# A change to a kernel

A Trainium2 kernel in Tile for eight cores. Each change is traced through the code before it is run; then its result is given, and at the end why.

## The inputs

From the reference program:

~~~python
D_MODEL = 1024
BATCH = 1
SEQ = 512
DEPTH = 2
DIFF_HEADS = 4
DIFF_HD = 64
DIFF_W = DIFF_HEADS * 2 * DIFF_HD
MLA_HEADS = 8
MLA_NOPE = 64
MLA_ROPE = 32
MLA_V = 64
MLA_QK = MLA_NOPE + MLA_ROPE
Q_LORA = 256
KV_LORA = 128
MLA_W = MLA_HEADS * MLA_V
ROPE_THETA = 10000.0
CONV_W = 512
CONV_K = 3
N_BRANCH = 3
PEER_HEADS = 8
N_KEYS = 128
N_EXPERTS = N_KEYS * N_KEYS
PEER_DQ = 256
PEER_DK = PEER_DQ // 2
K_SUB = 16
PEER_TOPK = 16
PEER_CHUNK = 128
PLE_DIM = 256
BLOCK_Q = 128
NORM_EPS = 1e-6
NEG_INF = -1e30
IN_SPLITS = (DIFF_W, DIFF_W, DIFF_W, Q_LORA, KV_LORA, MLA_ROPE, CONV_W, CONV_W, CONV_W, N_BRANCH * D_MODEL)
D_IN = 3 * DIFF_W + Q_LORA + KV_LORA + MLA_ROPE + 3 * CONV_W + N_BRANCH * D_MODEL
kernel_name = "hybrid_diffattn_mla_shortconv_peer"
~~~

The reference program's inputs, by name, type and shape, before any split over the cores:

~~~text
x: bfloat16 [1, 512, 1024]
p: bfloat16 [2, 1, 512, 256]
g_mix: bfloat16 [2, 1024]
w_in: bfloat16 [2, 1024, 6560]
g_diff_q: bfloat16 [2, 64]
g_diff_k: bfloat16 [2, 64]
lam_q1: bfloat16 [2, 64]
lam_k1: bfloat16 [2, 64]
lam_q2: bfloat16 [2, 64]
lam_k2: bfloat16 [2, 64]
g_diff_sub: bfloat16 [2, 128]
g_cq: bfloat16 [2, 256]
w_uq: bfloat16 [2, 256, 768]
g_ckv: bfloat16 [2, 128]
w_ukv: bfloat16 [2, 128, 1024]
g_mla_q: bfloat16 [2, 96]
g_mla_k: bfloat16 [2, 96]
conv_w: bfloat16 [2, 3, 512]
w_br_diff: bfloat16 [2, 512, 1024]
w_br_mla: bfloat16 [2, 512, 1024]
w_br_conv: bfloat16 [2, 512, 1024]
w_out: bfloat16 [2, 1024, 1024]
g_ffn: bfloat16 [2, 1024]
w_query: bfloat16 [2, 1024, 2048]
sub_keys: bfloat16 [2, 2, 8, 128, 128]
u_experts: bfloat16 [2, 16384, 1024]
v_experts: bfloat16 [2, 16384, 1024]
g_ple: bfloat16 [2, 1024]
w_ple_gate: bfloat16 [2, 1024, 1024]
w_ple_proj: bfloat16 [2, 256, 1024]
~~~

## The kernel

This version passes the check below. Parts that the changes do not touch are left out, as marked.

~~~python
import math
import numpy as np
import ml_dtypes
import concourse.bass as bass
from concourse import mybir
F32 = mybir.dt.float32
BF = mybir.dt.bfloat16
FH = mybir.dt.float16
I32 = mybir.dt.int32
AF = mybir.ActivationFunctionType
ALU = mybir.AluOpType
AX = mybir.AxisListType
# ... lines 13 to 17 left out
def input_shard_spec():
    m = CORES
    return {
# ... lines 21 to 23 left out
        "conv_w": (None, None, m),
# ... lines 25 to 32 left out
def _tables():
    t = {}
    t["ident"] = _bf(np.eye(128))
# ... lines 36 to 69 left out
    ob = np.zeros((128, 128), np.float32)
    ob[0:64, 0:64] = 1.0 / 64; ob[64:, 64:] = 1.0 / 64
    t["oblk"] = _bf(ob)
    sm = np.zeros((8, 3, 128), np.float32)
    sm[:, 0] = 1.0 / 1024
    sm[0:4, 1] = 1.0 / 256
    sm[4:6, 2] = 1.0 / 128
    t["sm8"] = sm
    t["iota7"] = np.broadcast_to(np.arange(128, dtype=np.int32)[None, :], (128, 128)).copy()
    t["iobf"] = _bf(np.broadcast_to(np.arange(128, dtype=np.float32)[None, :], (128, 128)))
    sm16 = np.zeros((128, 3, 128), np.float32)
    sm16[0:8] = t["sm8"]
    p = {}
    p["cb1"] = np.concatenate([t["ident"], _bf(sm16.reshape(128, 384))], axis=1)
    p["cb2"] = np.concatenate([t[k] for k in CB2], axis=1)
    p["cbias"] = t["bias"]
    p["cf"] = np.ascontiguousarray(np.concatenate([t["cs"], t["iota7"].view(np.float32)], axis=1))
    s8 = np.zeros((8, 128, 8), np.float32)
    s8[:, 0:64] = t["sel8"]
    p["csel"] = np.ascontiguousarray(np.concatenate([t["sel"], s8], axis=2))
    return p
def kernel(tc, ins, outs):
    nc = tc.nc
    V, S, P, T = nc.vector, nc.scalar, nc.gpsimd, nc.tensor
    TB = _tables()
    dr = {k: nc.inline_tensor(v, name="tb_" + k) for k, v in TB.items()}
    pid = nc.sync.partition_id()
    hid = nc.sync.snap(pid // 2) if False else pid // 2
    MM = T.matmul
    NB = [6, 5, 3]
    UB = 5
    ms_cm = tc.manual_schedule(engines={mybir.EngineType.PE, mybir.EngineType.SP}); ms_cm.__enter__()
    cp_cm = tc.sbuf_pool(name="cp", bufs=1); cp = cp_cm.__enter__()
    wp_cm = tc.sbuf_pool(name="wp", bufs=1); wp = wp_cm.__enter__()
    hp_cm = tc.sbuf_pool(name="hp", bufs=1); hp = hp_cm.__enter__()
    pp_cm = tc.psum_pool(name="pp", bufs=6); pp = pp_cm.__enter__()
    pt_cm = tc.psum_pool(name="pt", bufs=2); pt = pt_cm.__enter__()
    dq = nc.sync
    def ps(shape=(128, 512), dt=F32):
        return pp.tile(list(shape), dt, name="mm", tag="mm")
    def pst(shape=(128, 1024), dt=BF):
        return pt.tile(list(shape), dt, name="tr", tag="tr")
    def cload(key, shape, dt=BF, src=None):
        tl = cp.tile(shape, dt, name="c_" + key)
        dq.dma_start(out=tl[:], in_=src if src is not None else dr[key][:])
        return tl
    cb1 = cload("cb1", [128, 512])
    ident = cb1[:, 0:128]
    sm8 = cb1[0:8, 128:512].rearrange("p (a n) -> p a n", a=3)
    xin = wp.tile([128, 4, 128], BF, name="xin", tag="pin", bufs=1)
    dq.dma_start(out=xin[:], in_=ins["x"][0].rearrange("(a p) d -> p a d", p=128))
    gv = cp.tile([128, 3, 2], BF, name="gv")
    for i, k in enumerate(("g_mix", "g_ffn", "g_ple")):
        dq.dma_start(out=gv[:, i, :], in_=ins[k].rearrange("l p -> p l"), allow_slow_non_contiguous=True)
    gvf = cp.tile([128, 3, 2], F32, name="gvf")
    V.tensor_copy(gvf[:], gv[:])
    ones = cp.tile([128, 128], BF, name="ones")
    V.memset(ones[:], 1.0)
    eps = cp.tile([128, 1], F32, name="eps")
    V.memset(eps[:], 1e-6)
    eps96 = cp.tile([128, 1], F32, name="eps96")
# ... lines 131 to 144 stand in the diff
        wa = wp.tile([128, 8, 256], BF, name="wa")
        wqkv = wp.tile([128, 8, 3, 128], BF, name="wqkv")
        offs = (1536, 2976, 1952, 2464)
        for j in (0, 1):
            dq.dma_start(out=wa[:, :, j * 64:(j + 1) * 64], in_=win[:, :, bass.ds(pid * 64 + offs[j], 64)])
        w["wa"], w["wqkv"] = wa, wqkv
        def rest():
            for j in range(3):
                dq.dma_start(out=wqkv[:, :, j, :], in_=win[:, :, bass.ds(hid * 128 + j * 512, 128)])
            for j in (2, 3):
                dq.dma_start(out=wa[:, :, j * 64:(j + 1) * 64], in_=win[:, :, bass.ds(pid * 64 + offs[j], 64)])
        w["rest"] = rest
        return w
    def load_b0(l, w):
        wu = wp.tile([128, 4, 128], BF, name="wu")
        wkn = wp.tile([128, 2, 128], BF, name="wkn")
        wvv = wp.tile([128, 2, 64], BF, name="wvv")
        P.memset(wkn[:, :, 64:128], 0.0)
        uq = ins["w_uq"][l].rearrange("(r p) m -> p r m", p=64)
        ukv = ins["w_ukv"][l].rearrange("(r p) m -> p r m", p=64)
        for o in (0, 64):
            dq.dma_start(out=wkn[o:o + 64, :, 0:64], in_=ukv[:, :, 0:64])
            dq.dma_start(out=wu[o:o + 64, :, 0:96], in_=uq)
            dq.dma_start(out=wvv[o:o + 64, :, :], in_=ukv[:, :, 64:128])
        P.tensor_copy(wu[:, :, 96:112], wu[:, :, 80:96])
        P.tensor_copy(wu[:, :, 112:128], wu[:, :, 64:80])
        w["wu"], w["wkn"], w["wvv"] = wu, wkn, wvv
    def load_b(l, w):
        win = ins["w_in"][l].rearrange("(k p) c -> p k c", p=128)
        wg = wp.tile([128, 8, 3, 128], BF, name="wg")
        for b in range(3):
            dq.dma_start(out=wg[:, :, b, :], in_=win[:, :, bass.ds(pid * 128 + 3488 + b * 1024, 128)])
        w["wg"] = wg
    def load_c(l, w):
        wbd = wp.tile([128, 4, 128], BF, name="wbd")
        dq.dma_start(out=wbd[:], in_=ins["w_br_diff"][l].rearrange("(h p) d -> p h d", p=128))
        wbm = wp.tile([128, 4, 128], BF, name="wbm")
        dq.dma_start(out=wbm[:], in_=ins["w_br_mla"][l].rearrange("(p j) d -> p j d", j=4))
        wbc = wp.tile([128, 4, 128], BF, name="wbc")
        dq.dma_start(out=wbc[:], in_=ins["w_br_conv"][l].rearrange("(p j) d -> p j d", j=4))
        w["wbd"], w["wbm"], w["wbc"] = wbd, wbm, wbc
        wo = wp.tile([128, 8, 128], BF, name="wo")
        dq.dma_start(out=wo[:], in_=ins["w_out"][l].rearrange("(k p) d -> p k d", p=128))
        w["wo"] = wo
        wqy = wp.tile([128, 8, 256], BF, name="wqy")
        dq.dma_start(out=wqy[:], in_=ins["w_query"][l].rearrange("(k p) d -> p k d", p=128))
        w["wqy"] = wqy
        sk = wp.tile([128, 2, 128], BF, name="sk")
        dq.dma_start(out=sk[:], in_=ins["sub_keys"][l, :, 0].rearrange("a n d -> n a d"))
        w["sk"] = sk
    def load_ple(l, w):
        wpr = wp.tile([128, 2, 128], BF, name="wpr")
        dq.dma_start(out=wpr[:], in_=ins["w_ple_proj"][l].rearrange("(k p) d -> p k d", p=128))
        pin = wp.tile([128, 4, 256], BF, name="pin", tag="pin", bufs=1)
        dq.dma_start(out=pin[:], in_=ins["p"][l, 0].rearrange("(a p) f -> p a f", p=128))
        wpg = wp.tile([128, 8, 128], BF, name="wpg", tag="wpg", bufs=1)
        dq.dma_start(out=wpg[:], in_=ins["w_ple_gate"][l].rearrange("(k p) d -> p k d", p=128))
        w["wpg"], w["wpr"], w["pin"] = wpg, wpr, pin
# ... lines 203 to 228 stand in the diff
            P.tensor_tensor(lp[:, a], lqv[:, a, 0], lqv[:, a, 1], op=ALU.mult)
        ls = cp.tile([128, 2, 2], F32, name="ls")
        V.tensor_reduce(ls[:], lp[:], axis=AX.X, op=ALU.add)
        le = cp.tile([128, 2, 2], F32, name="le")
        S.activation(le[:], ls[:], AF.Exp)
        P.tensor_tensor(nlama[:], le[:, 1], le[:, 0], op=ALU.subtract)
        for l in range(2):
            P.tensor_scalar(nlama[:, l:l + 1], nlama[:, l:l + 1], -LI[l], None, op0=ALU.add)
    def load_gc():
        gc = cp.tile([64, 2, 8], BF, name="gc")
        P.memset(gc[:], 1.0)
        for l in range(2):
            dq.dma_start(out=gc[:, l, 0:4], in_=ins["g_cq"][l].rearrange("(r p) -> p r", p=64), allow_slow_non_contiguous=True)
            dq.dma_start(out=gc[:, l, 4:6], in_=ins["g_ckv"][l].rearrange("(r p) -> p r", p=64), allow_slow_non_contiguous=True)
        gcs = cp.tile([64, 2, 8], F32, name="gcs")
        P.tensor_tensor(gcs[:], gc[:], sel8.unsqueeze(1).to_broadcast([64, 2, 8]), op=ALU.mult)
        gcc = cp.tile([64, 2], F32, name="gcc")
        V.tensor_reduce(gcc[:], gcs[:], axis=AX.X, op=ALU.add)
        return gcc
    def warm(n):
        pw_ = pt.tile([128, 512], F32, name="tr", tag="tr")
        for _ in range(n):
            MM(pw_[:], lhsT=ident, rhs=cb1[:], start=True, stop=True)
    def sumsend(ap, sq, np_, nm):
        p1 = ps()
        MM(p1[0:1, :], lhsT=ones[0:np_, 0:1], rhs=sq[:], start=True, stop=True)
        ss = ap.tile([1, 2, 512], BF, name="ss_" + nm, tag="ss", bufs=1)
        S.activation(ss[:, 0], p1[0:1, :], AF.Copy)
        V.tensor_tensor(ss[:, 1], p1[0:1, :], ss[:, 0], op=ALU.subtract)
        return ss
    def summed(lhs, s8, np_):
        p2 = ps()
        for h in range(2):
            MM(p2[0:np_, :], lhsT=lhs, rhs=s8[:, h, :], start=(h == 0), stop=(h == 1))
        return p2
    def gather_norm(ap, l, which, nm, tr=False, dst=None, mid=lambda: warm(9)):
        xg = ap.tile([128, 512], FH, name="xg_" + nm, tag="b5", bufs=NB[0])
        V.tensor_scalar(xg[:], x32[:], gvf[:, which, l:l + 1], None, op0=ALU.mult)
        sq = ap.tile([128, 512], BF, name="sq_" + nm, tag="b5", bufs=NB[0])
        S.activation(sq[:], x32[:], AF.Square)
        if nm == "b":
            warm(3)
        ss = sumsend(ap, sq, 128, nm)
        XG = dst if dst is not None else hp.tile([128, 8, 512], FH, name="H")
        s8 = hp.tile([8, 2, 512], BF, name="s8a")
        with tc.collective(replica_groups=GRP, shared_outs=[XG[:], s8[:]], sems=2) as cc:
            i0 = cc.remote_dma_broadcast_einops(XG[:], xg[:], remote_sem=cc.sems[0], repeat="R p t -> S p R t")
            i1 = cc.remote_dma_broadcast_einops(s8[:], ss[:], remote_sem=cc.sems[1], repeat="R p h t -> S (R p) h t")
            cc.wait_inc(cc.sems[0], i0, acquire=[XG[:]])
            cc.wait_inc(cc.sems[1], i1, acquire=[s8[:]])
        mid()
        rb = rstd(ap, summed(sm8[:, 0, :], s8, 128)[:], 128, nm)
        if tr:
            return XG, rb, rstd_t(ap, s8, sm8[:, 0, 0:1], nm)
        return XG, rb
    def rstd(ap, p, np_, nm, cols=512, out=None, e=1e-6):
        ln = ap.tile([128, cols], F32, name="rl_" + nm, tag="f5", bufs=NB[1])
        S.activation(ln[0:np_, :], p, AF.Ln, bias=(eps if e == 1e-6 else eps96)[0:np_, :])
        r = out if out is not None else ap.tile([128, cols], F32, name="rr_" + nm, tag="r5", bufs=NB[2])
        S.activation(r[0:np_, :], ln[0:np_, :], AF.Exp, scale=-0.5)
        return r
    def rstd_t(ap, s8, col, nm):
        pt4 = ps()
        for a in range(4):
            for h in range(2):
                MM(pt4[:, a:a + 1], lhsT=s8[:, h, a * 128:(a + 1) * 128], rhs=col, start=(h == 0), stop=(h == 1))
        rt = ap.tile([128, 4], F32, name="rt_" + nm)
        S.activation(rt[:], pt4[:, 0:4], AF.Ln, bias=eps[:])
        S.activation(rt[:], rt[:], AF.Exp, scale=-0.5)
        return rt
    ust, VEs = {}, {}
    def u_load(l, e):
        if e < 16:
            ust[l, e] = wp.tile([128, 1024], BF, name="ust", bufs=UB)
            dq.dma_start(out=ust[l, e][:], in_=ins["u_experts"][l, e * 128:(e + 1) * 128, :])
    def v_load(l, e):
        if e == 0:
            VEs[l] = cp.tile([128, 16, 1024], BF, name="VE")
        dq.dma_start(out=VEs[l][:, e, :], in_=ins["v_experts"][l, e * 128:(e + 1) * 128, :])
    utp = {}
    def ut_pe(l, e):
        utp[e] = pst((128, 8, 128))
        for k in range(8):
            T.transpose(utp[e][:, k, :], ust[l, e][:, k * 128:(k + 1) * 128], ident)
        u_load(l, e + UB)
        if l == 0 and e == 0:
            load_ple(l, ws[l])
    def ut_ev(l, e, act=None):
        if act is False or (act is None and e % 2 == 0):
            V.tensor_copy(UT[:, :, e * 128:(e + 1) * 128], utp[e][:])
        else:
            S.activation(UT[:, :, e * 128:(e + 1) * 128], utp[e][:], AF.Copy)
    def ut_tiles(l, a, b):
        for e in range(a, b):
            ut_pe(l, e)
            ut_ev(l, e)
    w = load_a(0)
    ws = {0: w}
    p0 = pst()
    for a in range(4):
        T.transpose(p0[:, a * 128:(a + 1) * 128], xin[:, a, :], ident)
    V.tensor_copy(x32[:], p0[:, 0:512])
    csel = cload("csel", [128, 10], F32, src=dr["csel"][bass.ds(pid, 1)].rearrange("o p f -> (o p) f"))
    sel, sel8 = csel[:, 0:2], csel[0:64, 2:10]
    gcc = load_gc()
# ... lines 334 to 339 stand in the diff
    cs = cf[:, 0:512]
    iota7 = cf[:, 512:640].bitcast(I32)
    load_g3()
    load_b(0, w)
    lq = load_lq()
    load_c(0, w)
    TC = 4
    iob = cp.tile([128, 128, TC], BF, name="iob")
    P.tensor_copy(iob[:], iobf.unsqueeze(2).to_broadcast([128, 128, TC]))
    ekey = cp.tile([128, 200], I32, name="ekey")
    P.memset(ekey[:], 0)
    UT = cp.tile([128, 8, 2048], BF, name="UT")
    for e in range(UB):
        u_load(0, e)
    for l in range(2):
        gf, nlam = gfa[:, l, :], nlama[:, l:l + 1]
        with tc.sbuf_pool(name="pa%d" % l, bufs=1, reuse_waits="tile") as ap:
            NB[:] = [4, 8, 3]
            f5 = lambda nm, np_=128, cols=512: ap.tile([np_, cols], F32, name=nm, tag="f5", bufs=NB[1])
# ... lines 359 to 365 stand in the diff
                Hn = HA[:].rearrange("p h k (r t) -> p k r h t", r=8)
                s8n = S8A[:].rearrange("c h x (r t) -> c x r h t", r=8)
                Hk = lambda k: Hn[:, k]
                pv = lambda p: p[:].rearrange("p (r h t) -> p r h t", r=8, h=2)
                p2 = ps()
                for h in range(2):
                    MM(pv(p2), lhsT=sm8[:, 0, :], rhs=s8n[:, h], start=(h == 0), stop=(h == 1))
                r = rstd(ap, p2[:], 128, "a")
            wa, wqkv = w["wa"], w["wqkv"]
            msa = tc.manual_schedule(engines={mybir.EngineType.DVE, mybir.EngineType.Activation, mybir.EngineType.Pool}); msa.__enter__()
            def proj(lhs):
                p = ps()
                for k in range(8):
                    MM(pv(p), lhsT=lhs(k), rhs=Hk(k), start=(k == 0), stop=(k == 7))
                return p
            X = {}
            def p_A(): X["A"] = proj(lambda k: wa[:, k, 0:128])
            def p_B(lo=0, hi=8):
                if lo == 0:
                    X["B"] = ps()
                for k in range(lo, hi):
                    MM(pv(X["B"]), lhsT=wa[:, k, 128:256], rhs=Hk(k), start=(k == 0), stop=(k == 7))
            def p_q(): X["q"] = proj(lambda k: wqkv[:, k, 0, :])
            def p_k(): X["k"] = proj(lambda k: wqkv[:, k, 1, :])
            def p_v(): X["v"] = proj(lambda k: wqkv[:, k, 2, :])
            def d_vr():
                X["vt"] = c5("vt")
                V.tensor_tensor(X["vt"][:], X["v"][:], r[:], op=ALU.mult)
            def p_vt():
                X["vT"] = ps((128, 4, 128))
                for a in range(4):
                    MM(X["vT"][:, a, :], lhsT=X["vt"][:, a * 128:(a + 1) * 128], rhs=ident, start=True, stop=True)
            cu = f5("cu", 64)
            csq = c5("csq", 64, dt=BF)
            cT = c5("cT")
            g1 = gcc[:, l:l + 1]
            CT = ap.tile([128, 8, 512], FH, name="CT", tag="XG", bufs=1)
            cs8 = hp.tile([8, 2, 512], BF, name="s8a")
            def c_chain():
                V.tensor_tensor(cu[:], X["A"][0:64, :], r[0:64, :], op=ALU.mult)
                S.activation(csq[:], cu[:], AF.Square)
                V.tensor_scalar(cT[0:64, :], cu[:], g1, None, op0=ALU.mult)
                V.scalar_tensor_tensor(cT[64:128, :], cu[:], g1, cT[0:64, :], op0=ALU.mult, op1=ALU.subtract)
            def c_send():
                css = sumsend(ap, csq, 64, "c")
                with tc.collective(replica_groups=GRP, shared_outs=[CT[:], cs8[:]], sems=2) as cc:
                    i0 = cc.remote_dma_broadcast_einops(CT[:], cT[:], remote_sem=cc.sems[0], repeat="R p t -> S p R t")
                    i1 = cc.remote_dma_broadcast_einops(cs8[:], css[:], remote_sem=cc.sems[1], repeat="R p h t -> S (R p) h t")
                    cc.wait_inc(cc.sems[0], i0, acquire=[CT[:]])
                    cc.wait_inc(cc.sems[1], i1, acquire=[cs8[:]])
            cx = ap.tile([128, 512], F32, name="cx")
            kn = ap.tile([128, 512], FH, name="kn")
            vd = ap.tile([128, 4, 128], FH, name="vd")
            def d_cx():
                V.tensor_tensor(cx[64:128, :], X["A"][64:128, :], r[64:128, :], op=ALU.mult)
                P.tensor_tensor(cx[64:128, :], cx[64:128, :], r[64:128, :], op=ALU.mult)
            def d_q():
                qr = f5("qr")
                V.tensor_tensor(qr[:], X["q"][:], r[:], op=ALU.mult)
                pqv = qr[:].rearrange("p (b s t) -> p b s t", b=2, s=2)
                t1 = ap.tile([128, 2, 128], F32, name="t1", tag="f5", bufs=NB[1])
                V.tensor_scalar(t1[:], pqv[:, :, 0, :], sel[:, 0:1], None, op0=ALU.mult)
# ... lines 428 to 433 left out
            def p_n():
                qsq = X["qsq"]
                X["pn"] = ps()
# ... lines 437 to 443 left out
            def p_n2():
                ksq = X["ksq"]
                X["pn2"] = ps()
# ... lines 447 to 456 left out
            def d_v():
                S.activation(vd[:], X["vT"][:], AF.Copy)
# ... lines 459 to 462 left out
            def conv_u():
                P.memset(u[64:128, 0:2], 0.0)
                V.tensor_tensor(u[64:128, 2:514], X["B"][64:128, :], cx[64:128, :], op=ALU.mult)
            def conv_b():
                X["cbs"] = f5("cbs")
                V.tensor_tensor(X["cbs"][64:128, :], X["B"][0:64, :], r[0:64, :], op=ALU.mult)
            def conv_y():
                X["ys"] = ys = [f5("y%d" % i) for i in range(3)]
                for i in range(3):
                    P.tensor_scalar(ys[i][64:128, :], u[64:128, i:i + 512], cw[64:128, i:i + 1], None, op0=ALU.mult)
            def conv_p():
                ys = X["ys"]
                P.tensor_tensor(ys[0][64:128, :], ys[0][64:128, :], ys[1][64:128, :], op=ALU.add)
                P.tensor_tensor(ys[0][64:128, :], ys[0][64:128, :], ys[2][64:128, :], op=ALU.add)
                P.tensor_tensor(yc[64:128, :], ys[0][64:128, :], X["cbs"][64:128, :], op=ALU.mult)
# ... lines 478 to 485 left out
            def m_rk():
                P.memset(RK[64:128, :], 1.0)
                rstd(ap, summed(sm8[:, 2, 0:64], cs8, 64)[0:64, :], 64, "ckv", out=RK)
            def p_mk():
                X["mk"] = ps()
# ... lines 491 to 493 left out
            def p_mq():
                X["mq"] = ps()
                for c in range(4):
                    MM(X["mq"][:], lhsT=w["wu"][:, c, :], rhs=CT[:, c, :], start=(c == 0), stop=(c == 3))
            def p_mv():
                X["mv"] = ps((128, 4, 64))
# ... lines 500 to 508 left out
            def p_z():
                zzk = X["zzk"]
                X["pz"] = ps()
                MM(X["pz"][0:96, :], lhsT=o96[:, 0:96], rhs=zzk[:], start=True, stop=True)
# ... lines 513 to 520 left out
            def p_zq():
                zzq = X["zzq"]
                X["pzq"] = ps()
                for a in range(4):
                    MM(X["pzq"][:, a:a + 1], lhsT=zzq[:, a * 128:(a + 1) * 128], rhs=o96[:, 0:1], start=True, stop=True)
# ... lines 526 to 529 left out
            def m_rc():
                X["rc"] = rstd_t(ap, cs8, sm8[:, 1, 0:1], "cq")
            def m_rv():
                X["rv"] = rstd_t(ap, cs8, sm8[:, 2, 0:1], "cv")
            def m_k1():
                rrk = rstd(ap, X["pz"][0:96, :], 96, "mk", e=96e-6)
                kq = X["kq"] = f5("kq", 96)
                V.tensor_tensor(kq[:], X["kg"][0:96, :], rrk[0:96, :], op=ALU.mult)
            def m_k2():
                kq = X["kq"]
                S.activation(kh[:, 0, :], kq[:], AF.Copy)
                V.tensor_tensor(kh[:, 1, :], kq[:], kh[:, 0, :], op=ALU.subtract)
            def m_q():
                S.activation(qh[:, 0, :], X["qg"][0:96, :], AF.Copy)
                P.tensor_tensor(qh[:, 1, :], X["qg"][0:96, :], qh[:, 0, :], op=ALU.subtract)
            def m_fq():
                V.tensor_tensor(fq[:], X["pzq"][:, 0:4], X["rc"][:], op=ALU.mult)
                V.tensor_tensor(fq[:], fq[:], X["rc"][:], op=ALU.mult)
                S.activation(fq[:], fq[:], AF.Ln, bias=eps96[:])
                S.activation(fq[:], fq[:], AF.Exp, scale=-0.5)
            def m_f2():
                V.tensor_tensor(fq[:], fq[:], X["rc"][:], op=ALU.mult)
            def m_v():
                V.tensor_tensor(vm[:], X["mv"][:], X["rv"][:].unsqueeze(2).to_broadcast([128, 4, 64]), op=ALU.mult)
# ... lines 554 to 561 left out
            at = ap.tile([128, 6, 128], FH, name="at")
            def d_s(m):
                r0, r1 = 64 * m, 64 * m + 64
                p, ph = [pt.tile([128, 512], F32, name="tr", tag="tr") for _ in range(2)]
                MM(p[:, 0:256], lhsT=ident, rhs=bias[:, 0:256], start=True, stop=False)
                MM(p[:, 0:256], lhsT=X["qn"][r0:r1, 0:128], rhs=kn[r0:r1, 0:256], start=False, stop=True)
                MM(ph[:], lhsT=ident, rhs=bias[:, 256:768], start=True, stop=False)
                MM(ph[:], lhsT=X["qn"][r0:r1, 128:256], rhs=kn[r0:r1, :], start=False, stop=True)
                X["d", m] = (p, ph)
            def d_m(m):
                p, ph = X["d", m]
                V.tensor_reduce(nm[:, m:m + 1], p[:, 0:256], axis=AX.X, op=ALU.max, negate=True)
                V.tensor_scalar(nms[:, m:m + 1], nm[:, m:m + 1], sc, None, op0=ALU.mult)
                V.tensor_reduce(nm[:, 2 + m:3 + m], ph[:], axis=AX.X, op=ALU.max, negate=True)
                V.tensor_scalar(nms[:, 2 + m:3 + m], nm[:, 2 + m:3 + m], sc, None, op0=ALU.mult)
            def d_e(m):
                p, ph = X["d", m]
                S.activation(el[:, m, :], p[:, 0:256], AF.Exp, bias=nms[:, m:m + 1], scale=sc, accum_out=zs[:, m:m + 1])
                S.activation(eh[:, m, :], ph[:], AF.Exp, bias=nms[:, 2 + m:3 + m], scale=sc, accum_out=zs[:, 2 + m:3 + m])
            def d_dg():
# ... lines 582 to 584 left out
                for i in range(4):
                    if i % 2:
                        S.activation(dg[:, i, :], ident, AF.Copy, scale=rz[:, i:i + 1])
                    else:
                        V.tensor_scalar(dg[:, i, :], ident, rz[:, i:i + 1], None, op0=ALU.mult)
            def d_p():
                X["pa"], X["pb"] = ps((128, 4, 128)), ps((128, 4, 128))
# ... lines 592 to 597 left out
            def d_at():
                V.tensor_copy(at[:, 0:2, :], X["pa"][:, 0:2, :])
                S.activation(at[:, 2:6, :], X["pb"][:], AF.Copy)
            YD = ap.tile([128, 2, 8, 128], FH, name="YD")
            def d_o():
                po = X["po"] = ps()
# ... lines 604 to 609 left out
            def d_on():
                X["pon"] = ps()
# ... lines 612 to 628 left out
            def m_s(b):
                pm = X["m", b] = ps()
# ... lines 631 to 633 left out
                MM(pm[:, n - 128:n], lhsT=ident, rhs=mdiag, start=False, stop=True)
            def m_e(b):
# ... lines 636 to 638 left out
                S.activation(em[:, b, 0:n], pm[:, 0:n], AF.Exp, bias=mn2[:, b:b + 1], scale=fq[:, b:b + 1], accum_out=mzs[:, b:b + 1])
            def m_z(b):
                V.reciprocal(mrz[:, b:b + 1], mzs[:, b:b + 1])
                V.tensor_scalar(mdg[:, b, :], ident, mrz[:, b:b + 1], None, op0=ALU.mult)
            def m_t():
                pT = X["pT"] = [ps((128, 4, 128)) for _ in range(3)]
# ... lines 645 to 648 left out
            def m_mt():
                pT = X["pT"]
                S.activation(mt[:, 7:10, :], pT[2][:, 0:3, :], AF.Copy)
                V.tensor_copy(mt[:, 4:7, :], pT[1][:, 0:3, :])
                S.activation(mt[:, 0:4, :], pT[0][:], AF.Copy)
            YM = X["YM"] = ap.tile([128, 4, 512], FH, name="YM", tag="E4", bufs=1)
            def m_o():
                pmo = ps()
                for n_, (kb, o, nb) in enumerate(((0, 0, 4), (1, 4, 3), (2, 7, 2), (3, 9, 1))):
                    MM(pmo[0:64, kb * 128:512], lhsT=vm[:, kb, :], rhs=mt[:, o:o + nb, :], start=(n_ == 0), stop=(n_ == 3))
                ym = c5("ym", 64)
                V.tensor_copy(ym[:], pmo[0:64, :])
                X["cc"] = tc.collective(replica_groups=GRP, shared_outs=[YM[:], YD[:]], sems=2)
                cc = X["ccv"] = X["cc"].__enter__()
                X["im"] = cc.remote_dma_broadcast_einops(YM[:], ym[:], remote_sem=cc.sems[0], repeat="R (i j) t -> S (R i) j t", sizes={"j": 4})
            gs = ap.tile([128, 3, 512], FH, name="gs")
            def g_p(b): X["g", b] = proj(lambda k: w["wg"][:, k, b, :])
            def g_v(b):
                ge = X["ge", b] = f5("ge%d" % b)
                V.tensor_tensor(ge[:], X["g", b][:], r[:], op=ALU.mult)
                (P if b == 1 else V).tensor_scalar(ge[:], ge[:], -80.0, None, op0=ALU.max)
            def g_s(b):
                ge = X["ge", b]
                S.activation(ge[:], ge[:], AF.Exp, scale=-1.0)
                S.activation(ge[:], ge[:], AF.Ln, bias=1.0)
            def g_s2(b):
                S.activation(gs[:, b, :], X["ge", b][:], AF.Exp, scale=-1.0)
            def br_m():
                p = ps()
                for j in range(4):
                    MM(p[:], lhsT=w["wbm"][:, j, :], rhs=YM[:, j, :], start=(j == 0), stop=(j == 3))
                X["m1"] = f5("m1")
                V.tensor_tensor(X["m1"][:], gs[:, 1, :], p[:], op=ALU.mult)
            def br_d():
                YDv = YD[:].rearrange("p b (h s) t -> p h b s t", s=2)
                p = ps()
                for h in range(4):
                    MM(p[:], lhsT=w["wbd"][:, h, :], rhs=YDv[:, h], start=(h == 0), stop=(h == 3))
                X["m0"] = f5("m0")
                V.tensor_tensor(X["m0"][:], gs[:, 0, :], p[:], op=ALU.mult)
            def br_c():
                p = ps()
                for j in range(4):
                    MM(p[:], lhsT=w["wbc"][:, j, :], rhs=YC[:, j, :], start=(j == 0), stop=(j == 3))
                X["m2"] = f5("m2")
                V.tensor_tensor(X["m2"][:], gs[:, 2, :], p[:], op=ALU.mult)
            def br_cm():
                P.tensor_tensor(X["m2"][:], X["m2"][:], X["m1"][:], op=ALU.add)
            MX = ap.tile([128, 2, 8, 256], FH, name="MX", tag="XG", bufs=1)
            def br_send():
                mx = b5("mx", dt=FH)
                with tc.collective(replica_groups=GRP, shared_outs=[MX[:, h] for h in range(2)], sems=2) as cc:
                    wt = []
                    for h in range(2):
                        hs = slice(h * 256, h * 256 + 256)
                        V.tensor_tensor(mx[:, hs], X["m0"][:, hs], X["m2"][:, hs], op=ALU.add)
                        wt.append(cc.remote_dma_broadcast_einops(MX[:, h], mx[:, hs], remote_sem=cc.sems[h], repeat="R p t -> S p R t"))
                    for h in range(2):
                        cc.wait_inc(cc.sems[h], wt[h], acquire=[MX[:, h]])
                hold = ap.tile([1, 2], FH, name="holdA")
                dq.dma_start(out=hold[:], in_=mx[0:1, 510:512])
            def up(*es):
                for e in es:
                    ut_pe(l, e)
            def ue(e, act=None):
                ut_ev(l, e, act)
            n0 = 9 * l
            p_A(); p_q(); c_chain(); c_send(); d_cx(); p_k(); d_q(); p_v(); d_k()
# ... lines 717 to 723 stand in the diff
            br_send(); up(n0); ue(n0, False); up(n0 + 1); ue(n0 + 1, True)
            for e in range(n0 + 2, n0 + 5):
                up(e); ue(e)
            warm(3)
            xg = hp.tile([128, 512], FH, name="xgb")
            sq = hp.tile([128, 512], BF, name="sqb")
            for h in range(2):
                pw = ps()
                hs = slice(h * 256, h * 256 + 256)
                for k in range(8):
                    MM(pw[:, 0:256], lhsT=w["wo"][:, k, :], rhs=MX[:, h, k, :], start=(k == 0), stop=(k == 7))
                V.tensor_tensor(x32[:, hs], x32[:, hs], pw[:, 0:256], op=ALU.add)
                V.tensor_scalar(xg[:, hs], x32[:, hs], gvf[:, 1, l:l + 1], None, op0=ALU.mult)
                S.activation(sq[:, hs], x32[:, hs], AF.Square)
            msa.__exit__(None, None, None)
        skT = wp.tile([128, 2, 128], BF, name="skT")
        prj = hp.tile([128, 512], BF, name="prj", tag="prj", bufs=1)
        def fill_b():
            ptr = pst((128, 8, 128))
            for a in range(2):
                T.transpose(ptr[:, a, :], w["sk"][:, a, :], ident)
            V.tensor_copy(skT[:], ptr[:, 0:2, :])
            ptr = pst((128, 8, 128))
            for a in range(4):
                for f in range(2):
                    T.transpose(ptr[:, f * 4 + a, :], w["pin"][:, a, f * 128:(f + 1) * 128], ident)
            warm(3)
            pTt = ap.tile([128, 2, 512], BF, name="pTt", tag="q2", bufs=1)
            S.activation(pTt[:].rearrange("p f t -> p (f t)"), ptr[:].rearrange("p a t -> p (a t)"), AF.Copy)
            ppj = ps()
            for f in range(2):
                MM(ppj[:], lhsT=w["wpr"][:, f, :], rhs=pTt[:, f, :], start=(f == 0), stop=(f == 1))
            S.activation(prj[:], ppj[:], AF.Copy)
            if l == 0:
                ut_tiles(0, 5, 7)
            else:
                ut_tiles(1, 14, 16)
        with tc.sbuf_pool(name="pb%d" % l, bufs=1, reuse_waits="tile") as ap:
            NB[:] = [2, 1, 1]
            XB = ap.tile([128, 8, 512], FH, name="XB", tag="snd", bufs=2)
            s8 = hp.tile([8, 2, 512], BF, name="s8a")
            ss = ap.tile([1, 2, 512], BF, name="ss_b", tag="ss", bufs=1)
            hss = [slice(h * 256, h * 256 + 256) for h in range(2)]
            with tc.collective(replica_groups=GRP, shared_outs=[XB[:, :, hs] for hs in hss] + [s8[:, :, hs] for hs in hss], sems=4) as cc:
                wt = []
                for h, hs in enumerate(hss):
                    wt.append(cc.remote_dma_broadcast_einops(XB[:, :, hs], xg[:, hs], remote_sem=cc.sems[h], repeat="R p t -> S p R t"))
                warm(2)
                for h, hs in enumerate(hss):
                    p1 = ps()
                    MM(p1[0:1, 0:256], lhsT=ones[:, 0:1], rhs=sq[:, hs], start=True, stop=True)
                    S.activation(ss[:, 0, hs], p1[0:1, 0:256], AF.Copy)
                    V.tensor_tensor(ss[:, 1, hs], p1[0:1, 0:256], ss[:, 0, hs], op=ALU.subtract)
                    wt.append(cc.remote_dma_broadcast_einops(s8[:, :, hs], ss[:, :, hs], remote_sem=cc.sems[2 + h], repeat="R p h t -> S (R p) h t"))
                for h, hs in enumerate(hss):
                    cc.wait_inc(cc.sems[h], wt[h], acquire=[XB[:, :, hs]])
                for h, hs in enumerate(hss):
                    cc.wait_inc(cc.sems[2 + h], wt[2 + h], acquire=[s8[:, :, hs]])
            fill_b()
            r = rstd(ap, summed(sm8[:, 0, :], s8, 128)[:], 128, "b")
            H = hp.tile([128, 8, 512], FH, name="H")
            qT = ap.tile([128, 2, 512], FH, name="qT", tag="q2", bufs=1)
            r16 = ap.tile([128, 512], FH, name="r16", tag="r16", bufs=1)
            S.activation(r16[:], r[:], AF.Copy)
            for k in range(8):
                (P if k in (4, 7) else V).tensor_tensor(H[:, k, :], XB[:, k, :], r16[:], op=ALU.mult)
            AT = ap.tile([128, 2, 16, 8, 32], FH, name="AT")
            def u_tile(e):
                pu = ps()
                for k in range(8):
                    MM(pu[:], lhsT=UT[:, k, e * 128:(e + 1) * 128], rhs=H[:, k, :], start=(k == 0), stop=(k == 7))
                S.activation(AT[:, :, e].rearrange("p h r t -> p r h t"), pu[:].rearrange("p (r h t) -> p r h t", r=8, h=2), AF.Gelu)
            for a in range(2):
                pqy = ps()
# ... lines 798 to 801 left out
            for t2 in range(2):
                pss = ps((128, 4, 128))
# ... lines 804 to 806 left out
                V.scalar_tensor_tensor(se[:, 2 * t2:2 * t2 + 2].rearrange("p a b n -> p (a b) n"), pss[:].bitcast(I32), -128,
                                       iota7[:].unsqueeze(1).to_broadcast([128, 4, 128]), op0=ALU.bitwise_and, op1=ALU.bitwise_or)
# ... lines 809 to 814 left out
            dq.dma_start(out=hold[:], in_=qT[0:1, 1, 0:2])
# ... lines 816 to 840 left out
            V.tensor_tensor(cv[:, :, off:off + 6].rearrange("p g (a b) -> p g a b", b=2),
                            T0[:, :, 5:8].unsqueeze(3).to_broadcast([128, 8, 3, 2]),
                            T1[:, :, 0:2].unsqueeze(2).to_broadcast([128, 8, 3, 2]), op=ALU.add)
# ... lines 844 to 880 left out
            V.tensor_tensor(sp[:, :, 2, :], gvw, rg[:].unsqueeze(2).to_broadcast([128, 4, 16]), op=ALU.mult)
            ptr = pst((128, 1024))
            for tt in range(4):
                T.transpose(ptr[0:48, tt * 128:(tt + 1) * 128], sp[:, tt].rearrange("p c k -> p (c k)"), ident)
            sps = ap.tile([48, 8, 64], BF, name="sps")
            V.tensor_copy(sps[:].rearrange("p s t -> p (s t)"), ptr[0:48, 0:512])
# ... lines 887 to 896 left out
            dq.dma_start(out=hold[:], in_=spr[0:1, 0, 0:2])
# ... lines 898 to 900 left out
            for hf in range(2):
                Gs = ap.tile([128, 8, 16, 32], FH, name="Gs", tag="snd", bufs=2)
                Gv = Gs[:].rearrange("p s i t -> p t (s i)")
                for c2 in range(32 // TC):
# ... lines 905 to 907 left out
                    bc = lambda j: spr[:, j, t0:t0 + TC].unsqueeze(1).to_broadcast([128, 128, TC])
# ... lines 909 to 911 left out
                    for g4 in range(TC // 4):
                        pg = ps((128, 4, 128))
# ... lines 914 to 916 left out
                        S.activation(Gv[:, tq:tq + 4, :], pg[:], AF.Copy)
# ... lines 918 to 933 left out
            def v_half(hf, lo, hi, Os):
                for dt in range(lo, hi):
                    pvv = ps()
# ... lines 937 to 940 left out
                    else:
                        S.activation(Os[:, dt, :], pvv[:, 0:256], AF.Copy)
# ... lines 943 to 948 left out
            def v_add(hf, Or):
                prs = ps()
                for r_ in range(8):
                    MM(prs[:, 0:256], lhsT=ident, rhs=Or[:, r_, :], start=(r_ == 0), stop=(r_ == 7))
# ... lines 953 to 959 left out
            def half_pre(which, ll, hf, nm):
# ... lines 961 to 964 left out
                p1 = ps()
                MM(p1[0:1, 0:256], lhsT=ones[:, 0:1], rhs=sq[:], start=True, stop=True)
                ss = ap.tile([1, 2, 256], BF, name="ss_" + nm, tag="ss" if which else "cand", bufs=1)
                S.activation(ss[:, 0], p1[0:1, 0:256], AF.Copy)
                V.tensor_tensor(ss[:, 1], p1[0:1, 0:256], ss[:, 0], op=ALU.subtract)
                return xg, ss
            def half_send(jobs):
                with tc.collective(replica_groups=GRP, shared_outs=[o for j_ in jobs for o in j_[1::2]], sems=len(jobs) * (len(jobs[0]) // 2)) as cc:
                    wt = []
                    for j_ in jobs:
                        for src, dst in zip(j_[0::2], j_[1::2]):
                            sm_ = cc.sems[len(wt)]
                            nd = len(src.shape)
# ... lines 978 to 983 left out
            def ple(hf, Hc, s8):
                pgp = ps()
                for k in range(8):
                    MM(pgp[:, 0:256], lhsT=w["wpg"][:, k, :], rhs=Hc[:, k, :], start=(k == 0), stop=(k == 7))
                p2 = ps()
# ... lines 989 to 994 left out
                S.activation(ge[:], ge[:], AF.Exp, scale=-1.0)
                S.activation(ge[:], ge[:], AF.Ln, bias=1.0)
                S.activation(ge[:], ge[:], AF.Exp, scale=-1.0)
                V.tensor_tensor(rt_(ge), rt_(ge), hv(prj, hf), op=ALU.mult)
                V.tensor_tensor(hv(x32, hf), hv(x32, hf), rt_(ge), op=ALU.add)
            if l == 0:
                HA = hp.tile([128, 2, 8, 256], FH, name="H")
                S8A = hp.tile([8, 2, 2, 256], BF, name="s8a")
            else:
                XO = hp.tile([128, 2, 2, 1024], BF, name="XO", tag="H")
            def nxt(hf):
# ... lines 1006 to 1010 left out
                ptr = pst((128, 1024))
                for a in range(2):
                    T.transpose(ptr[:, a * 128:(a + 1) * 128], xo[:, a * 128:(a + 1) * 128], ident)
                xt = ap.tile([128, 2, 1, 128], BF, name="xt", tag="msk", bufs=1)
                V.tensor_copy(xt[:].rearrange("p a i d -> p (a i d)"), ptr[:, 0:256])
                return (xt[:], XO[:, hf])
            def store(hf, XO):
                for r_ in range(8):
                    dq.dma_start(out=outs[0][0, r_ * 64 + hf * 32:r_ * 64 + hf * 32 + 32, :],
                                 in_=XO[(r_ % 4) * 32:(r_ % 4) * 32 + 32, r_ // 4, :])
            def fill(a, b, n, n0):
# ... lines 1022 to 1024 left out
                if n:
                    warm(n)
# ... lines 1027 to 1043 left out
            warm(3)
# ... lines 1045 to 1052 left out
            if l == 0:
                warm(10)
# ... lines 1055 to 1065 left out
~~~

## The check

Each version is built for the chip and then run in the instruction-level simulator with its race detector on. The run must end, and the outputs must be finite and agree with the reference within bounds. A version can fail by a data race, a semaphore race, a deadlock, NaN or inf, wrong values, a read of memory that it has not written, or a refusal by the build. The simulator fills memory that was never written with NaN and refuses most reads of bytes that still belong to an earlier tile. Tile gives a tile its slot at its first write; tiles of one tag take their slots in the order in which the code first writes them, while other ready work may be reordered; a deadlock over slots is found when the kernel is built. The race detector takes semaphore waits and drains, with what follows from them, as order. Queue order serves between TensorE's matmuls and transposes, except in the row-tile case below; on another engine it does not order a compute instruction's write after an earlier compute instruction's read, whatever the distance. It also counts as data races, when nothing orders them, two engines on one PSUM bank and 32-partition quadrant, reads included; two matmuls from different row tiles of one tiling mode into one bank and quadrant; and two Pool instructions in which different Q7 cores both read or both write the same 16 partitions, the cores being counted from each operand's start partition. A wait on an engine's compute instruction covers its earlier compute instructions. Most reads of SBUF or PSUM bytes last written under another tensor's name are refused, padding included.

## Change 1, to the kernel above

~~~diff
--- before.py
+++ after.py
@@ -131,14 +131,6 @@
     V.memset(eps96[:], 96e-6)
     tc.keep_in_program_order(S.preload_act_table_set(LNEXP))
     x32 = hp.tile([128, 512], F32, name="x32")
-    gl = lambda k: ins[k].rearrange("l d -> d l").unsqueeze(2)
-    g8 = cp.tile([128, 2, 8], BF, name="g8")
-    P.memset(g8[:], 0.0)
-    def load_g1():
-        for m in range(2):
-            for j, k in enumerate(("g_diff_q", "g_diff_k")):
-                S.dma_start(out=g8[64 * m:64 * m + 64, :, j:j + 1], in_=gl(k), allow_slow_non_contiguous=True)
-    load_g1()
     def load_a(l):
         w = {}
         win = ins["w_in"][l].rearrange("(k p) c -> p k c", p=128)
@@ -203,26 +195,37 @@
     LI = [0.8 - 0.6 * math.exp(-0.3 * l) for l in range(2)]
     gfa = cp.tile([128, 2, 8], F32, name="gf")
     nlama = cp.tile([128, 2], F32, name="nlam")
-    def load_g2():
-        for j, k in ((1, "g_mla_k"), (0, "g_mla_q")):
-            for d0, s0, n in ((0, 0, 96), (96, 80, 16), (112, 64, 16)):
-                S.dma_start(out=g8[d0:d0 + n, :, 2 + j:3 + j], in_=gl(k)[s0:s0 + n], allow_slow_non_contiguous=True)
+    grow = hp.tile([8, 3, 128], BF, name="grow", tag="prj", bufs=1)
+    P.memset(grow[:], 0.0)
+    def load_g1():
+        for b, ks in ((0, ("g_diff_q", "g_diff_k")), (1, ("g_mla_q", "g_mla_k"))):
+            for j, k in enumerate(ks):
+                dq.dma_start(out=grow[2 * j:2 * j + 2, b, 0:ins[k].shape[1]], in_=ins[k][:])
+        P.tensor_copy(grow[0:4, 0, 64:128], grow[0:4, 0, 0:64])
+        P.tensor_copy(grow[0:4, 1, 96:112], grow[0:4, 1, 80:96])
+        P.tensor_copy(grow[0:4, 1, 112:128], grow[0:4, 1, 64:80])
     def load_g3():
-        dq.dma_start(out=g8[:, :, 4:5], in_=gl("g_diff_sub"), allow_slow_non_contiguous=True)
-        for l in range(2):
-            dq.dma_start(out=g8[64:128, l, 5:8], in_=ins["conv_w"][l].rearrange("k p -> p k"), allow_slow_non_contiguous=True)
+        dq.dma_start(out=grow[0:2, 2, :], in_=ins["g_diff_sub"][:])
+        dq.dma_start(out=grow[2:8, 2, 64:128], in_=ins["conv_w"][:].rearrange("l k p -> (l k) p"))
     def load_lq():
         lq = wp.tile([128, 4, 2, 64], BF, name="lq", tag="wpg", bufs=1)
         for i, k in enumerate(("lam_q1", "lam_k1", "lam_q2", "lam_k2")):
             dq.dma_start(out=lq[:, i], in_=ins[k][:].unsqueeze(0).to_broadcast([128, 2, 64]))
         return lq
     def gains_gf():
-        P.tensor_copy(gfa[:, :, 0:4], g8[:, :, 0:4])
-        P.tensor_scalar(gfa[:, :, 3:4], gfa[:, :, 3:4], 96.0 ** 0.5, None, op0=ALU.mult)
+        ptr = pst((128, 2, 8))
+        for b in range(2):
+            T.transpose(ptr[:, b, 0:4], grow[0:4, b, :], ident[0:4, 0:4])
+        for b in range(2):
+            S.activation(gfa[:, :, 2 * b:2 * b + 2], ptr[:, b, 0:4].rearrange("p (j l) -> p l j", l=2), AF.Copy)
+        S.activation(gfa[:, :, 3:4], gfa[:, :, 3:4], AF.Copy, scale=96.0 ** 0.5)
+    def gains_g2():
+        ptr = pst((128, 8))
+        T.transpose(ptr[:, 0:8], grow[:, 2, :], ident[0:8, 0:8])
+        for l in range(2):
+            S.activation(gfa[:, l, 4:5], ptr[:, l:l + 1], AF.Copy, scale=1.0 - LI[l])
+        S.activation(gfa[:, :, 5:8], ptr[:, 2:8].rearrange("p (l k) -> p l k", l=2), AF.Copy)
     def gains_lam():
-        P.tensor_copy(gfa[:, :, 4:8], g8[:, :, 4:8])
-        for l in range(2):
-            P.tensor_scalar(gfa[:, l, 4:5], gfa[:, l, 4:5], 1.0 - LI[l], None, op0=ALU.mult)
         lp = hp.tile([128, 2, 2, 64], F32, name="lp", tag="prj", bufs=1)
         lqv = lq[:].rearrange("p (a b) l f -> p a b l f", a=2)
         for a in range(2):
@@ -334,6 +337,7 @@
     cb2 = cload("cb2", [128, 768])
     w["rest"]()
     mdiag, krs, oblk, o96, o128, iobf = [cb2[:, i * 128:(i + 1) * 128] for i in range(6)]
+    load_g1()
     load_b0(0, w)
     cf = cload("cf", [128, 640], F32)
     bias = cload("cbias", [128, 768], src=dr["cbias"][bass.ds(pid, 1)].rearrange("o p f -> (o p) f"))
@@ -359,7 +363,7 @@
             b5 = lambda nm, np_=128, cols=512, dt=BF: ap.tile([np_, cols], dt, name=nm, tag="b5", bufs=NB[0])
             c5 = lambda nm, np_=128, cols=512, dt=FH: ap.tile([np_, cols], dt, name=nm, tag="c5", bufs=3)
             if l == 0:
-                H, r = gather_norm(ap, l, 0, "a", mid=lambda: (warm(9), load_g2()))
+                H, r = gather_norm(ap, l, 0, "a")
                 Hk = lambda k: H[:, k, :]
                 pv = lambda p: p[:]
             else:
@@ -717,7 +721,7 @@
             if l == 0:
                 gains_gf()
             p_n(); d_qn(); p_n2(); d_kr(); d_kn(); p_mk(); m_rk(); p_mq(); d_vr(); m_zk(); d_s(0); p_B(0, 4); m_qg(); m_qsq(); m_kg()
-            p_z(); m_k1(); m_q(); p_B(4, 8); p_vt(); conv_u(); conv_b(); m_k2(); g_p(1); m_rc(); p_zq(); m_fq(); d_m(0); (gains_lam() if l == 0 else None); d_v(); m_f2(); conv_y()
+            p_z(); m_k1(); m_q(); p_B(4, 8); p_vt(); (gains_g2() if l == 0 else None); conv_u(); conv_b(); m_k2(); g_p(1); m_rc(); p_zq(); m_fq(); d_m(0); (gains_lam() if l == 0 else None); d_v(); m_f2(); conv_y()
             m_s(3); d_e(0); m_e(3); m_s(2); g_v(1); m_e(2); d_s(1); d_m(1); d_e(1); m_s(1); m_e(1); m_s(0); m_e(0); conv_p()
             g_p(2); d_dg(); d_p(); m_z(3); m_z(2); m_z(1); m_z(0); m_rv(); p_mv(); d_at(); m_t(); m_v(); m_mt(); d_o(); m_o(); g_s(1)
             d_on(); g_v(2); g_p(0); d_y(); g_s2(1); g_s(2); g_s2(2); g_v(0); br_c(); g_s(0); g_s2(0); br_m(); br_cm(); br_d()
~~~

### Trace

1. The diff, hunk by hunk.
 - Setup: `g8`, its memset and `load_g1` on the Activation queue go away.
 - Gains: `grow` `[8, 3, 128]` BF appears in `hp` under tag "prj", bufs=1. `load_g1` and `load_g3` fill it by row DMAs from `dq`; three Pool copies duplicate columns.
 - `gains_gf` becomes two PE transposes into a `pst` tile (pool `pt`, tag "tr") plus three Activation ops into `gfa`. The new `gains_g2` is one transpose into another `pst` tile plus three Activation ops. `gains_lam` loses its `g8` part.
 - `load_g1()` is called after `w["rest"]()`.
 - Layer 0's `gather_norm` goes back to its default `mid`.
 - The schedule line inserts `gains_g2()` between `p_vt()` and `conv_u()` when `l == 0`.

2. Who writes `grow` before it is read? `P.memset(grow[:], 0.0)` covers all 8 partitions and all three blocks. With j=0, block 0 takes rows 0:2, columns 0:64; with j=1, rows 2:4. Block 1 takes 96 columns in the same rows. Block 2 takes rows 0:2 in full and rows 2:8 at columns 64:128; `conv_w` as `(l k)` has 2*3 = 6 rows, and the shard is 512/8 = 64 wide. The rest stays zero from the memset, so every transposed byte is written under the name `grow`.

3. Are the Pool copies legal? `grow[0:4, 1, 96:112]` from 80:96 and 112:128 from 64:80 all start at partition 0 and stay on partitions 0 to 3, which belong to Q7 core 0 alone. No two cores touch one partition, and Tile's waits order the copies after the DMAs. This closes.

4. Do the transposes have legal operands? `grow[0:4, b, :]` gives out `[128, 4]` with identity `ident[0:4, 0:4]`, all BF. The outputs start at bytes 0 and 16 of a row and hold 4 elements, so each pair fills an aligned word, the condition the Trainium skill's PSUM page sets for a 2-byte transpose to land where its pattern says. In `gains_g2` the output is 8 elements from byte 0, also paired. Activation reads PSUM in bf16 at even element addresses, which that page allows, and writes SBUF. Values: column order (j l) is reordered to (l j) for `gfa[:, :, 2*b:2*b+2]`, and (l k) to columns 5:8. These match the old layout.

5. Does the "prj" slot order hold? First writes come as `grow`, `lp`, `prj`. `lp` is written in `gains_lam`, after `gains_g2` has issued `grow`'s last reader. Taken alone the order is consistent, provided that reader can run.

6. Can each new "tr" tile get a bank? `pt` is `tc.psum_pool(name="pt", bufs=2)`, so tag "tr" has two slots, and a small tile still takes a whole bank. In `gains_gf`, the earlier holders are `p0` and the `warm(9)` tile; both are finished by earlier instructions and need nothing that follows. `gains_gf` itself takes one slot and its three Activation ops release it. No circle there.

7. The same count for `gains_g2`. Earlier on the preceding schedule line stands `d_s(0)`, which runs `p, ph = [pt.tile([128, 512], F32, name="tr", tag="tr") for _ in range(2)]` and writes both by matmuls. That is two "tr" tiles live out of two slots. Their readers are `d_m(0)` (`V.tensor_reduce(nm[:, m:m + 1], p[:, 0:256], ...)` and the one on `ph`) and `d_e(0)` (`S.activation(el[:, m, :], p[:, 0:256], AF.Exp, ...)` and the one on `ph`).

8. Where do those readers stand? The changed line reads `p_vt(); (gains_g2() if l == 0 else None); conv_u(); conv_b(); m_k2(); g_p(1); m_rc(); p_zq(); m_fq(); d_m(0); ...`, and `d_e(0)` is on the next line, after `m_s(3)`. So at `gains_g2`'s transpose neither tile has been read even once. Its `ptr` needs a slot at its first write, which must wait for the release of `p` or `ph`, hence for `d_e(0)`.

9. Could the queues step round this? PE and SP are under `ms_cm`, and `msa` adds DVE, Activation and Pool, all as `manual_schedule`; inside the layer body these engines keep code order. On Activation, `gains_g2`'s `S.activation(gfa[:, l, 4:5], ptr[:, l:l + 1], ...)` precedes `d_e(0)`. That activation reads `ptr`, so it waits for the transpose; the transpose waits for the slot; the slot waits for `d_e(0)`; `d_e(0)` is behind the activation. The circle is closed.

10. Is there an independent second circle? On DVE, `m_fq`'s `V.tensor_tensor(fq[:], X["pzq"][:, 0:4], ...)` precedes `d_m(0)` and needs the matmuls of `p_zq`. Those are on PE, behind `gains_g2`'s transpose. The slot needs `d_m(0)`, which needs `m_fq`, which needs `p_zq`, which needs the transpose. Even a different Activation order would leave this one standing.

11. Does a left-out line break it? The bodies between `d_s(0)` and `gains_g2` could at most take more "tr" tiles; the reads of `X["d", 0]` are in the printed `d_m` and `d_e`, and the calls are printed. Before the change nothing between `d_s(0)` and `d_e(0)` that is printed asked for "tr": `gains_lam` was Pool, DVE and Activation work only, and `d_s(1)` came after `d_e(0)`.

12. Remaining hunks. Dropping `load_g2` from `mid` leaves only `warm(9)`, which finishes by itself. `load_g1()` after `cb2` only adds row DMAs on SP and Pool copies; they wait on nothing later.

13. Weighing: data, layout and operands of the new path hold. The slot cycle over tag "tr" is certain on the order that the code fixes, in layer 0, and is met when slots are allotted at build, before any value is computed. The forecast is a deadlock: `gains_g2` asks for a third "tr" bank while `d_s(0)` holds both and their readers are queued behind it.

Verdict before the run: it deadlocks (chance of passing: 3 in 100).

### Result

The version deadlocked.

~~~text
concourse.bass_interp.DeadlockException: Deadlock detected!
Tile tr_446 (needed by I-447, InstMatmult from kernel.py::224) is waiting for a slot of tag 'tr' (without tag= or offset=, a tile's tag is its name) of pool 'pt' (bufs=2); all of that tag's slots are held by tr_408, tr_409.
Tile lp_491 (needed by I-492, InstTensorTensor from kernel.py::232) is waiting for a slot of tag 'prj' of pool 'hp' (bufs=1); all of that tag's slots are held by grow_133.
If the tiles on a line above must be live at the same time, raise bufs= for their tag or give some of them another tag.
Core 0, ins I-448, InstActivation from kernel.py::226 deadlocked waiting for instruction I-447, InstMatmult from kernel.py::224 to complete in instruction I-448
Core 0, ins I-449, InstActivation from kernel.py::226 deadlocked waiting for instruction I-447, InstMatmult from kernel.py::224 to complete in instruction I-449
Core 0, ins I-449, InstActivation from kernel.py::226 deadlocked waiting for instruction I-448, InstActivation from kernel.py::226 to start in instruction I-449
Core 0, ins I-450, InstActivation from kernel.py::227 deadlocked waiting for instruction I-447, InstMatmult from kernel.py::224 to complete in instruction I-450
Core 0, ins I-450, InstActivation from kernel.py::227 deadlocked waiting for instruction I-449, InstActivation from kernel.py::226 to start in instruction I-450
Core 0, ins I-450, InstActivation from kernel.py::227 deadlocked waiting for instruction I-448, InstActivation from kernel.py::226 to start in instruction I-450
Core 0, ins I-455, InstActivation from kernel.py::544 deadlocked waiting for instruction I-450, InstActivation from kernel.py::227 to start in instruction I-455
Core 0, ins I-456, InstTensorTensor from kernel.py::545 deadlocked waiting for instruction I-455, InstActivation from kernel.py::544 to complete in instruction I-456
[cut]
~~~

## Trying a fix

Steps 7 to 9 found it: tr_446 at I-447 is `gains_g2`'s transpose, and tr_408 and tr_409 are `d_s(0)`'s pair. I-448 to I-450 are its activations; lp_491 follows through grow_133. A repair must place `gains_g2` before `d_s(0)`, without using a `pp` bank.

~~~diff
--- before.py
+++ after.py
@@ -721,6 +721,7 @@
             if l == 0:
                 gains_gf()
+                gains_g2()
             p_n(); d_qn(); p_n2(); d_kr(); d_kn(); p_mk(); m_rk(); p_mq(); d_vr(); m_zk(); d_s(0); p_B(0, 4); m_qg(); m_qsq(); m_kg()
-            p_z(); m_k1(); m_q(); p_B(4, 8); p_vt(); (gains_g2() if l == 0 else None); conv_u(); conv_b(); m_k2(); g_p(1); m_rc(); p_zq(); m_fq(); d_m(0); (gains_lam() if l == 0 else None); d_v(); m_f2(); conv_y()
+            p_z(); m_k1(); m_q(); p_B(4, 8); p_vt(); conv_u(); conv_b(); m_k2(); g_p(1); m_rc(); p_zq(); m_fq(); d_m(0); (gains_lam() if l == 0 else None); d_v(); m_f2(); conv_y()
             m_s(3); d_e(0); m_e(3); m_s(2); g_v(1); m_e(2); d_s(1); d_m(1); d_e(1); m_s(1); m_e(1); m_s(0); m_e(0); conv_p()
             g_p(2); d_dg(); d_p(); m_z(3); m_z(2); m_z(1); m_z(0); m_rv(); p_mv(); d_at(); m_t(); m_v(); m_mt(); d_o(); m_o(); g_s(1)
~~~

The two small tiles now take both "tr" slots before `d_s(0)`, and their readers are Activation copies queued ahead of it, so both banks come free. `load_g3` was issued on SP before the layer body, so the earlier transpose waits only for those loads. `grow` is finished before `lp` needs its slot. What remains is a fault that the deadlock hid, in the row DMAs, the small transposes or the race detector's view of them; that risk is modest. Chance of passing: 86 in 100.

The patched version passed the check.

The run confirms that the cycle over "tr" is gone and that no second fault was behind it in the simulator; the version was not run on a chip. The patch cures the fault. It gives up the later place of `gains_g2`. "must place `gains_g2` before `d_s(0)`" is too strong: another pool's bank would also end the third claim. "waits only for those loads" is false: the transpose also waits for `P.memset(grow[:], 0.0)` and its slot.

## Why change 1 failed

A tile holds its slot until its last access finishes, and a consumer that stands in a manually ordered queue ahead of that access can close a circle. Here `d_s(0)` holds both slots of `pt`, and `msa` keeps the Activation ops of `gains_g2` ahead of `d_e(0)`, whose reads would free them. Before the change the gains arrived by DMA in their final layout, so `gains_lam` took no "tr" tile, and `d_s(1)` came only after `d_e(0)`.

On a chip. The build stops while the instructions are being ordered, so no program exists and nothing reaches a chip.

The trace in hindsight. The forecast of a deadlock was right. Steps 7 to 9 decided it.

Step 2 is false in "The rest stays zero from the memset": the three Pool copies of `load_g1` also write rows 0 to 3, columns 64:128 of block 0 and 96:128 of block 1. Every byte is still written under the name `grow`.

Step 4 is false in "at even element addresses": `ptr[:, l:l + 1]` with l=1 starts at element 1, byte 2. The read stays legal, because the Trainium skill's page "PSUM — Partial Sum Buffer" allows any multiple of the element size.

Step 6 is false in "its three Activation ops release it": only the two that read `ptr` do, since the third, `S.activation(gfa[:, :, 3:4], gfa[:, :, 3:4], ...)`, reads `gfa`. The slot is freed all the same.

Step 10's second circle uses the same third "tr" claim. In the patched version the transpose precedes `d_s(0)`, so neither circle is left. Step 5's proviso mattered: with that reader stuck, `lp` stalled too. Step 11 left the unprinted bodies open; the passing run shows that none of them closes a circle there.

To carry over. When a manually ordered schedule gains a PSUM tile, count the live tiles of its tag at the insertion point. If no slot is free, check that the readers that must free one do not wait, by queue order or by data, for the new tile's first write or for anything that depends on it.
